# A change to a kernel

A Trainium2 kernel in raw Bass. Each change is traced through the code before it is run; then its result is given, and at the end why.

## The inputs

From the reference program:

~~~python
D_MODEL = 1024
BATCH = 1
SEQ = 256
DEPTH = 2
N_MIXERS = 4
HEAD_DIM = 64
N_HEADS = D_MODEL // HEAD_DIM
ROT_DIM = HEAD_DIM // 4
ROPE_THETA = 500000.0
Q_BLOCK = 128
DIL_CONFIGS = ((128, 1), (512, 4), (2048, 16))
N_HEADS_DIL = 8
DIL_GROUP_WIDTH = N_HEADS_DIL * HEAD_DIM
DIL_IN_WIDTH = len(DIL_CONFIGS) * 3 * DIL_GROUP_WIDTH
IDX_HEADS = 8
IDX_DIM = 64
TOPK_TOKENS = 256
DSA_IN_WIDTH = 3 * D_MODEL + IDX_HEADS * IDX_DIM + IDX_DIM + IDX_HEADS
MOBA_BLOCK = 256
MOBA_TOPK = 3
MOBA_Q_CHUNK = 32
D_FF = 4 * D_MODEL
PLE_DIM = 256
EPS = 1e-6
GRID_W = 64
CTX_LEN = 256
ROPE_THETA_2 = 10000.0
N_MOD = 6
MLA_HEADS = 8
MLA_NOPE = 64
MLA_ROPE = 32
MLA_V = 64
MLA_Q_RANK = 384
MLA_KV_RANK = 256
POOL_WINDOWS = (2, 4, 8, 16)
POOL_WIDTH = 512
POOL_GROUP = POOL_WIDTH // len(POOL_WINDOWS)
MIX0_IN = MLA_Q_RANK + MLA_KV_RANK + MLA_ROPE + POOL_WIDTH
MIX0_OUT = MLA_HEADS * MLA_V + POOL_WIDTH
GQA_HEADS = 8
GQA_KV_HEADS = 2
GQA_HEAD_DIM = 128
D_FF_2 = 2816
CONV_W = 3
def setup_inputs(seed=0):
    out = dict(first_inputs(seed))
    for name, value in second_inputs(seed + 1).items():
        if name != "x":
            out[name + "_2"] = value
    return out
def setup_inputs(seed=0):
    import zlib
    import numpy as np
    out = dict(_drawn_inputs(seed))
    spreads = {}
    factors = {'g_ple': 7.303,
     'ctx_2': 2.94,
     'b_mod_2': 2.848,
     'mla_g_q_2': 8.0,
     'mla_g_kv_2': 8.0,
     'pool_scale_2': 6.97,
     'gqa_g_q_2': 8.0,
     'gqa_g_k_2': 8.0,
     'ffn_conv_b_2': 8.0}
    for name, (base, spread) in spreads.items():
        noise = np.random.default_rng([zlib.crc32(name.encode()), seed]).standard_normal(out[name].shape)
        drawn = base * np.exp(spread * noise) if base else spread * noise
        out[name] = __import__('jax').numpy.asarray(drawn.astype(out[name].dtype))
    for name, factor in factors.items():
        out[name] = (out[name] * factor).astype(out[name].dtype)
    return out
~~~

## The kernel

This version passes the check below. Parts that the changes do not touch are left out, as marked.

~~~python
from contextlib import ExitStack
import concourse.bass as bass
import numpy as np
from concourse import mybir
F32 = mybir.dt.float32
F32R = mybir.dt.float32r
I32 = mybir.dt.int32
ALU = mybir.AluOpType
ACT = mybir.ActivationFunctionType
AX = mybir.AxisListType
P = 128
D = 1024
S = 256
T2 = 2 * S
KD = D // P
# ... lines 16 to 29 left out
SPLIT = 3
# ... lines 31 to 86 left out
    def after(self, family, key=None):
# ... lines 88 to 95 left out
def build(nc, A, out, noted, dry_stop=None):
    C = Counting(noted)
    with ExitStack() as ctx:
        for f in FAMILIES:
            C.sems[f] = ctx.enter_context(nc.semaphore(f))
# ... lines 101 to 104 left out
        def sb(name, shape, dt=F32):
            return ctx.enter_context(nc.sbuf_tensor(name, shape, dt))
# ... lines 107 to 123 left out
        cos1, sin1 = cossin[:, 0, :], cossin[:, 1, :]
# ... lines 125 to 130 left out
        cc = sb("cc", [P, KD, 2])
# ... lines 132 to 135 left out
        ps = ctx.enter_context(nc.psum_tensor("ps", [P, 8, 512], F32))
        def arena(name, shape, off, dt=F32):
            n = int(np.prod(shape[1:])) * 4
            assert off + n <= 65536, (name, off + n)
            return nc.alloc_sbuf_tensor_at(name, shape, dt, offset=HH0 + off)
        K = 1024
        rows = arena("rows", [P, 4, P], 62 * K)
# ... lines 143 to 149 stand in the diff
        sbt = arena("sbt", [P, 2, 384], 24 * K)
        sbe = arena("sbe", [P, 2, 384], 27 * K)
        sbl = arena("sbl", [P, 3, 384], 30 * K)
        sbf = arena("sbf", [P, 3, 384], 35 * K)
        sba = arena("sba", [P, 4, 384], 40 * K)
        o2 = arena("o2", [P, 2, 8, S], 46 * K, F32R)
        qk2 = arena("qk2", [P, 24, S], 0)
# ... lines 157 to 188 left out
        def mod_weights(m):
            n = m["slot"]
            return idle_half[:, 2 + 4 * n:6 + 4 * n, S:T2] if n < 3 else modw[:, n - 3, :, :]
        def mod_sum(st, a):
            if st["i"] < 5:
                return y[:, 4 * a:4 * a + 4, S:T2]
            if st["i"] == 9:
                return last_sums[a][:, :, :]
            return work[:, :, :, :].rearrange("p a b c -> p (a b) c") if a else sq[:, :, :].rearrange("p a (b c) -> p (a b) c", b=2)
# ... lines 198 to 200 left out
        phases = []
        def linear(name, W, nk, cols, T, kind, mode="T", m=P, xin=("u", 0), kmax=8, tok0=0, k0=0, split=True, last=None):
            job = dict(kind="linear", name=name, evac=kind, T=T, mode=mode, m=m, x=xin, tok0=tok0, groups=[])
            for g, (c0, nc_) in enumerate(cols):
# ... lines 205 to 208 left out
                for kn in sizes:
                    ck = dict(job=job, g=g, k=a, kn=kn, C=nc_, src=W[(k0 + a) * P:(k0 + a + kn) * P, c0:c0 + nc_],
# ... lines 211 to 220 left out
        def pairs(c0, n, w=256):
# ... lines 222 to 306 left out
        def jobs_at(name):
            return min((c["r"] for c in chunks if c["job"]["name"] == name), default=len(chunks))
        def unbroken(p, q):
# ... lines 310 to 312 left out
            if "stick_qk" in (p["name"], q["name"]):
                return False
            return all(o["kind"] == "linear" and "stat" not in o and o["evac"] != "gate" for o in between)
# ... lines 316 to 325 stand in the diff
            room = share.get(job["name"], 0)
            if (job.get("stat") or job["name"] == "stick_qk") and ck["g"] + 1 == len(job["groups"]):
# ... lines 328 to 353 stand in the diff
                        place += 1
                    mod_place[place] = st
                    free_at = place
        assert not todo or dry_stop is not None
# ... lines 358 to 404 left out
        gi = 0
# ... lines 406 to 418 left out
        def tail(p, g):
            return bool(p.get("stat")) and g + 1 == len(p["groups"])
        def tail_square(p, j):
            return sq[:, 1, j * S:(j + 1) * S] if p["T"] == S else sq[:, j, :]
        VREADS = {"qk1", "gate", "relu2", "y", "gated", "gated2", "conv", "poolw"}
        group_sem = {}
        for p in phases:
            if p["kind"] == "linear":
                for g in p["groups"]:
# ... lines 428 to 436 stand in the diff
            return [], [s + 2, s + SPLIT] if p["name"] in ("dil_out", "pool_w") else [s + SPLIT]
# ... lines 438 to 466 left out
        latent_bank = next((p["groups"][0][0]["gi"] % 2 * 2 for p in phases if p.get("name") == "uv"), 0)
        entry_i = next((p["i"] for p in phases if p["kind"] == "entry"), None)
# ... lines 469 to 513 left out
        def acc(g, T, cols=None):
            if g["job"]["evac"] == "qk1":
                return ps[:, g["gi"] % 2, :].rearrange("p (j c) -> p j c", j=2)
            b = (g["gi"] % 2) * 2
# ... lines 518 to 525 stand in the diff
                for pair in range(4):
                    for q in range(2):
# ... lines 528 to 585 left out
        def at(family, key=None):
            return C.sems[family], C.after(family, key)
# ... lines 588 to 592 left out
        def _(sp):
            with nc.allow_non_contiguous_dma(reason="small"):
                sp.dma_start(squares[:, 0:2, :], A["const_squares"][:, 0:2 * P].rearrange("p (j c) -> p j c", j=2)).then_inc(loaded["ident"], 16)
                for c in chunks:
                    r = c["r"]
                    for m in mod_dma.get(r, ()):
# ... lines 599 to 602 left out
                        for unit in range(2):
                            c0 = (m["c"] + unit) * 512
# ... lines 605 to 639 left out
        def _(pe):
            def up(family, key=None):
                return C.sems[family], C.raised("tensor", family, key)
# ... lines 643 to 673 left out
                    pe.wait_ge(*at(group_sem[c["gi"] - 2], ("group", c["gi"] - 2)))
# ... lines 675 to 688 left out
            pending = []
# ... lines 690 to 731 left out
                    pe.wait_ge(*at(group_sem[c["gi"] - 2 + t], ("group", c["gi"] - 2 + t)))
# ... lines 733 to 793 left out
            def linear_pe(p):
                T = p["T"]
                idle(p.get("idle", 0))
                for g, grp in enumerate(p["groups"]):
                    for c in grp:
# ... lines 799 to 801 left out
                            pe.wait_ge(*at(group_sem[c["gi"] - 2], ("group", c["gi"] - 2)))
# ... lines 803 to 805 left out
                        if p["mode"] == "T":
# ... lines 807 to 816 left out
                            for n, ((j, c0, m), k) in enumerate(steps):
# ... lines 818 to 821 left out
                                st, en = c["first"] and k == ks[0], c["last"] and k == ks[-1]
# ... lines 823 to 861 left out
                        step = context_step(p, g, grp.index(c))
# ... lines 863 to 880 left out
                        if p["name"] == "stick_v" and g == 1:
# ... lines 882 to 888 left out
                            for q in () if c["first"] else (2, 3, 0, 1):
                                if q == 0:
                                    pe.wait_ge(*at("rstd_ready", 1))
# ... lines 892 to 894 left out
                    if p["name"] == "stick_qk" and g == 0:
                        pe.wait_ge(loaded["more_rows"], 16 * 5)
                        pe.wait_ge(*at("turned_copied", ("ctx", 1)))
# ... lines 898 to 909 left out
                    if p["name"] == "dil_qk0" and g == 2:
                        pe.wait_ge(*at("turned_copied", (p["sums"], "root")))
                    swap_pending()
                    if rotation(p, g):
                        pending.append((p, g))
                if p["i"] + 1 == final_i:
# ... lines 916 to 921 stand in the diff
                        last = mm(ps[:, 4, 0:T], ones, tail_square(p, j), False, j == 1)
# ... lines 923 to 942 left out
            def ple_pe(p, half):
# ... lines 944 to 948 left out
                pe.wait_ge(*at(group_sem[c["gi"] - before], ("group", c["gi"] - before)))
                s = c["s"] % SPLIT
                for g in embedding_banks(p)[2 * half:2 * half + 2]:
                    for j in range(2):
                        o = ps[:, g, j * S:(j + 1) * S]
                        for k in range(2):
                            c0 = k * D + (2 * g + j) * P
# ... lines 956 to 975 left out
            def mod_products(r):
                st = mod_place.get(r)
                if st is None:
                    return
                pe.wait_ge(*at("mod_taken", ("set", st["i"])))
# ... lines 981 to 983 left out
                last.then_inc(*up("mod_added", st["i"]))
            def mod_turn(r):
                st = mod_place.get(r)
                if st is None:
                    return
                pe.wait_ge(*at("mod_rows", st["i"]))
                for j in range(4):
                    last = pe.transpose(ps[:, 6, j * P:(j + 1) * P], modrow[:, j * P:(j + 1) * P], ident)
                last.then_inc(*up("mod_turned", st["i"]))
            def context_turned(q):
                if q == 2:
                    pe.wait_ge(loaded["ctx"], 16)
                for k in (2 * q, 2 * q + 1):
# ... lines 997 to 1015 stand in the diff
                    for sem, value in ended(i):
# ... lines 1017 to 1041 left out
                elif kind == "stick":
# ... lines 1043 to 1055 left out
                    pe.wait_ge(*at("group_read_s", ("group", phases[i - 1]["groups"][0][0]["gi"])))
# ... lines 1057 to 1062 left out
                elif kind == "softmax":
                    units = softmax_units(p["what"])
                    wide = p["what"] == "dil"
                    bank_w = 384 if wide else 512
# ... lines 1067 to 1072 stand in the diff
                                pe.wait_ge(*at("max_ready", (i, n - 2)))
                            if not wide and n >= 4:
                                pe.wait_ge(*at("weights_exp", (i, n - 4)))
                        for j, (_, rhs, col) in enumerate(us[0]["prod"]):
                            width = rhs.shape[-1]
                            c0 = 0
                            while c0 < width:
# ... lines 1080 to 1145 left out
                    ahead = dict(mla=2, dil=1, gqa=4)[p["what"]]
                    for m in range(ahead):
                        if p["what"] == "mla" and m == 1:
                            pool_pe(phases[i - 1])
                            second = phases[i - 2]["groups"][1][0]["gi"]
# ... lines 1151 to 1157 stand in the diff
                    behind_turn = dict(dil={7: (1,)}, mla={15: (6,)}, gqa={14: (0,), 15: (2,)})[p["what"]]
                    behind_attend = dict(dil={}, mla={13: (4,), 14: (7,)}, gqa={13: (1,), 14: (3, 4)})[p["what"]]
                    def banks_left():
                        for n in range(N - 4, N):
                            if wide and n % 2 * 2 == q["groups"][0][0]["gi"] % 2 * 2 and n >= N - 2:
                                pe.wait_ge(*at("max_ready", (i, n)))
                            if not wide and score_bank(p["what"], n) // 2 == q["groups"][0][0]["gi"] % 2:
# ... lines 1165 to 1186 left out
        def _(act):
            def up(family, key=None):
                return C.sems[family], C.raised("scalar", family, key)
            def own():
                return C.sems[C.last["scalar"][0]], C.last["scalar"][1]
            def split_high(s):
                if s >= len(splits):
                    return
                c = splits[s]
                n = c["kn"] * c["C"]
                act.wait_ge(landed[c["r"] % RAW], 16 * (c["r"] // RAW + 1))
                if s >= SPLIT:
                    act.wait_ge(*at("weights_used", s - SPLIT))
                act.wait_ge(*own())
                nc.scalar.activation(whi[:, s % SPLIT, 0:n], raw[:, c["r"] % RAW, 0:n], ACT.Copy).then_inc(
                    *up("weights_high", s))
# ... lines 1203 to 1218 left out
                nc.scalar.activation(small[:, 48:50], ps[:, 5, 0:2 * P].rearrange("p (t c) -> p t c", t=2)[:, :, 0], ACT.Copy).then_inc(
                    *up("turned_copied", (i, "root")))
# ... lines 1221 to 1229 stand in the diff
                nc.scalar.activation(silu[:, 0, :], vec[:, ROW["c_2"]:ROW["c_2"] + 8], ACT.Exp, scale=-1.0).then_inc(
                    *up("scalar_step"))
# ... lines 1232 to 1234 left out
            pending = []
            heads = [0]
            def head_rstd_pending():
                while pending:
# ... lines 1239 to 1245 left out
                    nc.scalar.activation(dst, dst, ACT.Exp, scale=-0.5).then_inc(*up("rstd_ready", ("head", n)))
# ... lines 1247 to 1394 left out
            def evac(p, grp):
# ... lines 1396 to 1415 left out
                elif kind == "v":
                    nt = T // P
                    C_ = c["C"]
# ... lines 1419 to 1424 left out
                    if name in ("stick_v", "stick_w") or name.startswith("dil_v"):
                        c0 = dict(stick_v=g * 512, stick_w=768)[name] if name.startswith("stick") else int(name[-1]) * 512 + g * C_
# ... lines 1427 to 1509 left out
            def mod_rows(r):
                st = mod_place.get(r)
# ... lines 1512 to 1554 left out
            for p in phases:
                kind, i = p["kind"], p["i"]
                early, late = late_splits(p)
# ... lines 1558 to 1565 left out
                if kind == "init":
# ... lines 1567 to 1576 left out
                    act.dma_start(xin[:, 2:4, :], A["ctx_2"][0].rearrange("(t p) d -> p t d", p=P)).then_inc(loaded["ctx"], 16)
# ... lines 1578 to 1586 left out
                    split_high(1)
                    for g in range(4):
                        if g >= 2:
                            act.wait_ge(*at("stat_summed", (1, g - 2)))
                        act.wait_ge(*own())
                        act.wait_ge(*at("normed", ("x", g)))
# ... lines 1593 to 1602 stand in the diff
                    act.wait_ge(*own())
                    nc.scalar.activation(rstd[:, 0:S], lnv[:, 0:S], ACT.Exp, scale=-0.5).then_inc(*up("rstd_ready", 1))
# ... lines 1605 to 1639 left out
                elif kind == "linear":
                    if "sums" in p:
                        rstd_of(p["sums"], S)
# ... lines 1643 to 1649 stand in the diff
                            root_columns(p["sums"])
                        if p.get("stat") and grp[0]["g"] >= 1:
# ... lines 1652 to 1659 left out
                        for c in grp[:-1]:
                            if c["s"]:
                                split_high(c["s"] + SPLIT)
# ... lines 1663 to 1684 stand in the diff
                        latent_behind(p, grp[0]["g"])
                        if p["name"].startswith("ff_out") and grp[0]["g"] == 2:
# ... lines 1687 to 1716 left out
                elif kind == "scale":
                    gate = phases[i - 1]
# ... lines 1719 to 1733 left out
                elif kind == "stick":
                    values = phases[i - 1]["groups"][0]
# ... lines 1736 to 1749 left out
                elif kind == "softmax":
                    units = softmax_units(p["what"])
                    N = len(units)
                    def exp_(u):
# ... lines 1754 to 1756 left out
                        W = u["W"]
# ... lines 1758 to 1766 left out
                    def copy_(u):
                        n = u["n"]
                        W = u["W"]
# ... lines 1770 to 1796 left out
                    step, lag = (2, 1) if p["what"] == "mla" else (1, 3)
                    for u in units[0:step]:
                        exp_(u)
                        if p["what"] == "mla":
                            pool_high(i, u["n"])
                    for n in range(0, N, step):
                        for u in units[n + step:n + 2 * step]:
                            exp_(u)
                        if p["what"] == "mla" and n < 4:
# ... lines 1806 to 1813 stand in the diff
                            high_(units[n - lag])
                    for u in units[N - lag:]:
# ... lines 1816 to 1828 left out
        def _(dve):
            def up(family, key=None):
                return C.sems[family], C.raised("vector", family, key)
            def own():
                return C.sems[C.last["vector"][0]], C.last["vector"][1]
            def split_low(s):
                if s >= len(splits):
                    return
                c = splits[s]
                n = c["kn"] * c["C"]
                dve.wait_ge(*at("weights_high", s))
                dve.wait_ge(*own())
                nc.vector.tensor_tensor(wlo[:, s % SPLIT, 0:n], raw[:, c["r"] % RAW, 0:n], whi[:, s % SPLIT, 0:n].bitcast(F32), ALU.subtract).then_inc(
                    *up("weights_low", s))
# ... lines 1843 to 1958 left out
            def pool_low(t):
# ... lines 1960 to 1962 left out
                nc.vector.scalar_tensor_tensor(ul[:, 4 + t, :], ps[:, 4 + t, :], sc, uh[:, 4 + t, :].bitcast(F32), ALU.mult, ALU.subtract).then_inc(
                    *up("group_read_v", ("pool", t)))
                C.note("group_read_v", ("group", pool_group))
            def first_half_added(p, g):
                l, which = p["mod"]
                for k in (2 * g, 2 * g + 1):
                    for s_, sl in segs(p["T"]):
                        dve.wait_ge(*own())
                        nc.vector.scalar_tensor_tensor(h[:, k, sl], y[:, k, sl], mod_at(l, which, k, s_), h[:, k, sl], ALU.mult, ALU.add).then_inc(
                            *up("vector_step"))
            def angles():
                dve.wait_ge(loaded["pos"], 16)
                dve.wait_ge(loaded["freq"], 16)
                dve.wait_ge(*own())
                nc.vector.tensor_copy(ang[:, :], posi[:, :]).then_inc(*up("vector_step"))
                dve.wait_ge(*own())
                nc.vector.tensor_scalar(ang[:, :], ang[:, :], freq[:, 0:1], None, ALU.mult).then_inc(*up("vector_step"))
                magic = 12582912.0
                c1 = 6.28125
# ... lines 1982 to 1988 stand in the diff
                    dve.wait_ge(*own())
                    nc.vector.tensor_scalar(y[:, 0, 0:S], y[:, 0, 0:S], magic, magic, ALU.add, ALU.subtract).then_inc(
                        *up("vector_step"))
                    dve.wait_ge(*own())
                    nc.vector.scalar_tensor_tensor(t, y[:, 0, 0:S], -c1, ang[:, :], ALU.mult, ALU.add).then_inc(
                        *up("vector_step"))
                    dve.wait_ge(*own())
                    nc.vector.scalar_tensor_tensor(t, y[:, 0, 0:S], -c2, t, ALU.mult, ALU.add).then_inc(
                        *up("vector_step"))
                    dve.wait_ge(*own())
                    nc.vector.scalar_tensor_tensor(t, y[:, 0, 0:S], -c3, t, ALU.mult, ALU.add).then_inc(
                        *up("vector_step"))
                    dve.wait_ge(*own())
                    nc.vector.tensor_scalar(t, t, off * 2 * np.pi, 3.1415925, ALU.add, ALU.min).then_inc(
                        *up("vector_step"))
                    dve.wait_ge(*own())
                    nc.vector.tensor_scalar(t, t, -3.1415925, None, ALU.max).then_inc(*up("normed", "angles"))
            def conditioning():
                dve.wait_ge(*at("weights_exp", "cond"))
                dve.wait_ge(*own())
                nc.vector.tensor_scalar(silu[:, :, :], silu[:, :, :], 1.0, None, ALU.add).then_inc(*up("vector_step"))
                dve.wait_ge(*own())
                nc.vector.reciprocal(silu[:, :, :], silu[:, :, :]).then_inc(*up("vector_step"))
                gain_q = vec[:, ROW["gqa_g_q"]:ROW["gqa_g_q"] + 1]
                dve.wait_ge(*own())
                nc.vector.tensor_scalar(gain_q, gain_q, P ** -0.5, None, ALU.mult).then_inc(*up("vector_step"))
                for n, name in enumerate(("c_2", "c_ctx_2")):
                    dve.wait_ge(*own())
                    nc.vector.tensor_tensor(cc[:, :, n], vec[:, ROW[name]:ROW[name] + 8], silu[:, n, :], ALU.mult).then_inc(
                        *up("vector_step"))
            pending = []
# ... lines 2020 to 2040 left out
            def rotate_pending():
                while pending:
                    q, g = pending.pop()
                    tile = rotation(q, g)[0]
                    if turned_ahead:
                        turned_ahead.pop()
                    else:
                        turn_pairs(q, g)
                    if q["evac"] in ("qg", "kg"):
                        t, rs = ((tile, y[:, swaps[0] % 2, :].rearrange("p (t c) -> p t c", t=2)) if q["evac"] == "qg"
                                 else (kg[:, :, :], y[:, 2:4, :]))
                        dve.wait_ge(*at("rstd_ready", ("head", swaps[0])))
                        dve.wait_ge(*own())
                        nc.vector.tensor_tensor(t, t, rs, ALU.mult).then_inc(*up("rotated", swaps[0]))
                    swaps[0] += 1
# ... lines 2056 to 2079 left out
            def fold_squares(p, g):
                T = p["T"]
                pair = [sq[:, g % 2, j * S:(j + 1) * S] if T == S else sq[:, j, :] for j in range(2)]
                total = rstd[:, 0:T]
                dve.wait_ge(*at("stat_squares", (p["i"], g)))
                if g >= 1:
                    dve.wait_ge(*own())
                    nc.vector.tensor_tensor(total, total, pair[0], ALU.add).then_inc(*up("vector_step"))
                dve.wait_ge(*own())
                nc.vector.tensor_tensor(total, pair[0] if g == 0 else total, pair[1], ALU.add).then_inc(
                    *up("squares_folded", (p["i"], g)))
# ... lines 2091 to 2143 left out
            def mod_keep(r):
                st = mod_place.get(r)
                if st is None:
                    return
                l, c0, c1, nv = st["l"], st["c0"], st["c1"], len(st["vecs"])
# ... lines 2149 to 2151 left out
                dve.wait_ge(*at("mod_turned", st["i"]))
                for s_ in range(nv):
                    dve.wait_ge(*own())
                    nc.vector.tensor_tensor(dst[:, :, :, s_], sums[:, :, :, s_, 0], base, ALU.add).then_inc(*up("mod_kept", st["i"]))
                for which in (1, 4):
                    if c0 <= 2 * which < c1:
                        scales = modc[:, l, 8 * which:8 * which + 8, 0:nv]
# ... lines 2159 to 2177 stand in the diff
                b = hd % 3
                dve.wait_ge(*at("weights_exp", (stick_i, hd)))
# ... lines 2180 to 2182 left out
                nc.vector.scalar_tensor_tensor(sbf[:, b, :], ps[:, 2 + hd % 4, 0:384], 0.0, sbl[:, b, :], ALU.max, ALU.add).then_inc(
# ... lines 2184 to 2186 left out
                nc.vector.tensor_tensor(f, f, past2, ALU.mult).then_inc(*up("fail_ready", (stick_i, hd)))
            def stick_mask(hd):
# ... lines 2189 to 2191 left out
                nc.vector.scalar_tensor_tensor(a, a, 1.0, past2, ALU.min, ALU.mult).then_inc(*up("masked", (stick_i, hd)))
# ... lines 2193 to 2197 left out
            def stick_scaled(p, g):
# ... lines 2199 to 2201 left out
                nc.vector.scalar_tensor_tensor(
                    (k1 if g % 2 else q1)[:, g // 2 * 2:g // 2 * 2 + 2, :], acc(c, S), 1.0 if g % 2 else HD ** -0.5, root_wide(2), ALU.mult, ALU.mult).then_inc(
# ... lines 2204 to 2222 left out
            for p in phases:
                kind, i = p["kind"], p["i"]
                early, late = late_splits(p)
# ... lines 2226 to 2290 left out
                elif kind in ("join", "scale"):
# ... lines 2292 to 2303 left out
                    def residual_low(k):
                        dve.wait_ge(*at("operand_high", (i, k)))
                        dve.wait_ge(*own())
                        nc.vector.scalar_tensor_tensor(ul[:, k, 0:S], h[:, k, 0:S], gain(p, k, "pre"), uh[:, k, 0:S].bitcast(F32), ALU.mult, ALU.subtract).then_inc(
                            *up("operand_low", (i, k)))
                    if kind == "join":
                        dve.wait_ge(*at("rstd_ready", i - 1))
# ... lines 2311 to 2325 left out
                elif kind == "linear":
                    if p["name"] == "stick_qk":
                        stick_projections(p)
                    for grp in p["groups"] if p["name"] not in ("stick_qk", "stick_w", "dil_w") else ():
                        if p["mode"] == "V":
# ... lines 2331 to 2354 stand in the diff
                        if p["name"] == "dil_qk0" and g == 1:
                            dve.wait_ge(*at("rstd_ready", p["sums"]))
                            for turn in (cos1, sin1):
                                dve.wait_ge(*own())
                                nc.vector.tensor_tensor(turn, turn, rstd[:, 0:S], ALU.mult).then_inc(*up("vector_step"))
                        if p["evac"] == "gate":
# ... lines 2361 to 2403 left out
                elif kind == "softmax":
                    units = softmax_units(p["what"])
                    N = len(units)
                    def max_(u):
# ... lines 2408 to 2411 left out
                        if u["mask"] is not None:
# ... lines 2413 to 2418 left out
                            nc.vector.tensor_tensor_reduce(
                                thirds(pr[:, n % 4, 0:W]), ps[:, bank:bank + 2, 0:384] if t > 1 else ps[:, bank, 0:384],
                                thirds(masks[:, u["mask"]:u["mask"] + W]),
                                -u["scale"], -NEG, ALU.add, ALU.min, accum_out=small[:, b:b + 1]).then_inc(*up("max_ready", (i, n)))
                        else:
                            dve.wait_ge(*own())
                            nc.vector.tensor_reduce(small[:, b:b + 1], ps[:, score_bank(p["what"], n), 0:W], AX.X, ALU.max, negate=True).then_inc(*up("max_ready", (i, n)))
                    def norm_(u):
# ... lines 2427 to 2431 left out
                        nc.vector.tensor_scalar(pr[:, n % 4, 0:W], pr[:, n % 4, 0:W], small[:, 12 + b:13 + b], None, ALU.mult).then_inc(
                            *up("weights_normed", (i, n)))
                    def low_(u):
                        t0 = u["col"] - u["q"] * P
                        dve.wait_ge(*at("operand_high", (i, u["pair"])))
                        dve.wait_ge(*own())
                        nc.vector.tensor_tensor(ul[:, u["opair"], t0:t0 + S], ps[:, 6 + u["pair"] % 2, 0:S], uh[:, u["opair"], t0:t0 + S].bitcast(F32), ALU.subtract).then_inc(
# ... lines 2439 to 2445 stand in the diff
                        for u in units[0:step]:
                            norm_(u)
                            pool_low(u["n"])
                    turned_first = lambda n: p["what"] == "dil" and n % 4 == 1
                    for n in range(0, N, step):
                        for u in units[n + step:n + 2 * step] if not turned_first(n) else ():
# ... lines 2452 to 2459 stand in the diff
                            pool_low(2 + n // 2)
                        if turned_first(n):
                            max_(units[n + 1])
                        if step == 1 and n >= lag and units[n - lag]["ends"]:
                            low_(units[n - lag])
                    for u in units[N - lag:]:
                        if u["ends"]:
                            low_(u)
                elif kind == "final":
                    dve.wait_ge(*at("rstd_ready", i - 1))
                    dve.wait_ge(*at("turned", (i, 7)))
                    for t in range(2):
                        dve.wait_ge(*own())
                        nc.vector.tensor_scalar(xin[:, t, 512:1024], ps[:, output_bank(t, 1), :], small[:, 50 + t:51 + t], None, ALU.mult).then_inc(
# ... lines 2474 to 2494 left out
~~~

## The check

Each version is built for the chip and then run in the instruction-level simulator with its race detector on. The run must end, and the outputs must be finite and agree with the reference within bounds. A version can fail by a data race, a semaphore race, a deadlock, NaN or inf, wrong values, a read of memory that it has not written, or a refusal by the build. The simulator fills memory that was never written with NaN and refuses most reads of bytes that still belong to an earlier tile.

## Change 1, to the kernel above

~~~diff
--- before.py
+++ after.py
@@ -143,7 +143,6 @@
         xin = arena("xin", [P, 4, D], 46 * K)
         posi = arena("posi", [P, S], 40 * K, I32)
         ang = arena("ang", [P, S], 41 * K)
-        turns = arena("turns", [P, 2, S], 42 * K)
         q1 = arena("q1", [P, 8, S], 0)
         k1 = arena("k1", [P, 8, S], 8 * K)
         v1 = arena("v1", [P, 2, D], 16 * K)
@@ -316,10 +315,9 @@
         sets = []
         for a, b in [(n, n + 2) for n in range(0, 16, 2)] + [(16, 20), (20, 24)]:
             sets.append(dict(i=len(sets), l=a // 12, c0=a % 12, c1=a % 12 + b - a, vecs=(0, 1) if b - a == 2 else (0,)))
-        share = dict(stick_v=2, stick_out=1, ff_in0=2, ff_out0=2, dil_qk0=1, dil_v0=1, dil_qk1=1, dil_v1=1,
-                     ff_out1=2, up00=4, down00=4, up01=4, down01=4)
+        share = dict(stick_v=2, stick_qk=2, stick_out=1, ff_in0=1, ff_out0=2, dil_v0=1, dil_v1=1, ff_in1=1, ff_out1=2, up00=4, down00=4, up01=4, down01=4)
         mod_steps, mod_place, mod_dma, mod_tiles = {}, {}, {}, []
-        todo = [(st, c, k) for st in sets for c in range(st["c0"], st["c1"], 2) for k in range(KD)]
+        todo = [(st, c, k, v) for st in sets for c in range(st["c0"], st["c1"], 2) for k in range(KD) for v in st["vecs"]]
         free_at, early = 1, 0
         for ck in chunks:
             r, job = ck["r"], ck["job"]
@@ -328,26 +326,25 @@
                 room = 0
             if r + 1 < len(chunks) and phases[chunks[r + 1]["job"]["i"] - 1]["kind"] in ("stick", "softmax") and chunks[r + 1]["job"] is not job:
                 room = 0
-            if job["name"] == "ff_in0" and ck["g"] not in (1, 4, 7, 9, 12, 14):
-                room = 0
-            if job["name"] == "stick_v" and r > 2:
-                room = 0
-            if job["name"] == "stick_out" and ck["g"] == 2:
+            if job["name"] == "ff_in0" and ck["g"] == 0 or job["name"] == "stick_v" and r > 2 or job["name"] == "stick_qk" and ck["g"] > 1:
                 room = 0
             while room > 0 and todo and r >= free_at and (todo[0][0]["i"] < 5) == (r < jobs_at("mix_p")):
-                st, c, k = todo[0]
-                n = len(mod_tiles)
-                early += st["i"] < 5
-                slot = n % 3 if st["i"] < 5 else 3 + (n - early) % 2
-                earlier = [m for m in mod_tiles if m["slot"] == slot]
-                if earlier and earlier[-1]["r"] == r:
-                    break
+                st, c, k, v = todo[0]
+                if v == 0:
+                    n = len(mod_tiles)
+                    early += st["i"] < 5
+                    slot = n % 3 if st["i"] < 5 else 3 + (n - early) % 2
+                    earlier = [m for m in mod_tiles if m["slot"] == slot]
+                    if earlier and earlier[-1]["r"] == r:
+                        early -= st["i"] < 5
+                        break
+                    m = dict(n=n, set=st, c=c, k=k, slot=slot, nth=len(earlier), earlier=earlier[-1] if earlier else None)
+                    mod_tiles.append(m)
+                    mod_dma.setdefault((earlier[-1]["r"] if earlier else r - 3) + 7, []).append(m)
                 todo.pop(0)
-                m = dict(n=n, set=st, c=c, k=k, slot=slot, nth=len(earlier), earlier=earlier[-1] if earlier else None, r=r)
-                mod_tiles.append(m)
-                mod_steps.setdefault(r, []).append(m)
-                mod_dma.setdefault((earlier[-1]["r"] if earlier else r - 3) + 7, []).append(m)
-                room -= len(st["vecs"])
+                mod_tiles[-1]["r"] = r
+                mod_steps.setdefault(r, []).append((mod_tiles[-1], v))
+                room -= 1
                 if not todo or todo[0][0] is not st:
                     place = r + 2
                     while place + 3 < len(chunks) and not unbroken(chunks[place]["job"], chunks[place + 3]["job"]):
@@ -428,9 +425,13 @@
                     group_sem[g[0]["gi"]] = "group_read_v" if p["evac"] in VREADS else "group_read_s"
                 if p.get("stat") == "y":
                     group_sem[p["groups"][-1][0]["gi"]] = "group_read_s"
+        def behind_tail(p):
+            if p["kind"] != "linear" or not p.get("stat") or len(p["groups"][-1]) > 1:
+                return []
+            return [g[-1]["s"] + SPLIT for g in p["groups"][1 if p["name"] == "dil_out" else 2:3]]
         def late_splits(p):
             if p["kind"] == "linear" and p["name"] == "uv":
-                return [], [g[-1]["s"] + SPLIT for g in p["groups"]]
+                return [], [p["groups"][-1][-1]["s"] + SPLIT]
             if p["kind"] != "linear" or phases[p["i"] + 1]["kind"] in ("linear", "final", "dump", "cnorm"):
                 return [], []
             s = p["groups"][-1][-1]["s"]
@@ -518,8 +519,9 @@
             return ps[:, b:b + 2, 0:T]
         def segs(T):
             return [(s, slice(s * S, (s + 1) * S)) for s in range(T // S)]
+        grouped_bank = max([2 - p["groups"][0][0]["gi"] % 2 * 2 for p in phases if p.get("name") == "gqa_v"], default=0)
         def score_bank(what, n):
-            return (n + (latent_bank if what == "mla" else 0)) % 4
+            return (n + (latent_bank if what == "mla" else grouped_bank)) % 4
         def softmax_units(what):
             units = []
             if what == "dil":
@@ -916,6 +918,8 @@
                     output_sums(p)
                 elif p.get("stat"):
                     pe.wait_ge(*at("squares_folded", (p["i"], 2)))
+                    if entry_i is not None and p["i"] == entry_i - 4:
+                        pe.wait_ge(*at("rstd_ready", "ctx"))
                     mm(ps[:, 4, 0:T], ones, rstd[:, 0:T], True, False)
                     for j in range(2):
                         pe.wait_ge(*at("stat_squares", (p["i"], "tile", j)))
@@ -997,19 +1001,19 @@
                     for t in range(2):
                         last = pe.transpose(ps[:, 4 + q, (k % 2) * S + t * P:(k % 2) * S + (t + 1) * P], xin[:, 2 + t, k * P:(k + 1) * P], ident)
                 last.then_inc(*up("turned", ("ctx", q)))
-            def last_linear(i):
+            def last_linear(i, what):
                 if swaps[0]:
                     pe.wait_ge(*at("rotated", swaps[0] - 1))
                 latent = phases[i - 1]["evac"] == "poolw"
                 p = phases[i - 2] if latent or phases[i - 1]["name"] == "dil_w" else phases[i - 1]
-                for grp in p["groups"][0:1] if latent else p["groups"][-2:]:
+                for grp in p["groups"][0:1] if latent else p["groups"][-2:] if what != "gqa" else ():
                         pe.wait_ge(*at(group_sem[grp[0]["gi"]], ("group", grp[0]["gi"])))
             for p in phases:
                 kind, i = p["kind"], p["i"]
                 if kind not in ("linear", "cnorm"):
                     swap_pending()
                 if kind == "softmax":
-                    last_linear(i)
+                    last_linear(i, p["what"])
                 elif kind == "stick":
                     pass
                 elif kind not in ("apply", "join", "scale", "entry", "cnorm"):
@@ -1067,6 +1071,9 @@
                     heads_of = 2 if p["what"] != "gqa" else 1
                     def scores(m):
                         us = units[m * heads_of:(m + 1) * heads_of]
+                        if p["what"] == "gqa" and m == 2:
+                            values = phases[i - 1]["groups"][0][0]["gi"]
+                            pe.wait_ge(*at(group_sem[values], ("group", values)))
                         for u in us:
                             n = u["n"]
                             if wide and n >= 2:
@@ -1151,7 +1158,7 @@
                             pe.wait_ge(*at(group_sem[second], ("group", second)))
                         scores(m)
                     if wide:
-                        pe.wait_ge(*at("mod_kept", 3))
+                        pe.wait_ge(*at("mod_kept", max(st["i"] for r, st in mod_place.items() if r < jobs_at("dil_out"))))
                         last_values(0, 3)
                     q = phases[i + 1]
                     before_turn = dict(dil={7: (0,)}, mla={15: (5,)}, gqa={})[p["what"]]
@@ -1221,9 +1228,9 @@
             def angles():
                 act.wait_ge(*at("normed", "angles"))
                 act.wait_ge(*own())
-                nc.scalar.activation(sin1, turns[:, 0, :], ACT.Sin).then_inc(*up("scalar_step"))
-                act.wait_ge(*own())
-                nc.scalar.activation(cos1, turns[:, 1, :], ACT.Sin).then_inc(*up("scalar_step"))
+                nc.scalar.activation(sin1, sin1, ACT.Sin).then_inc(*up("scalar_step"))
+                act.wait_ge(*own())
+                nc.scalar.activation(cos1, cos1, ACT.Sin).then_inc(*up("scalar_step"))
                 nc.scalar.preload_act_table_set("natural_log_exp_and_others")
             def conditioning_exp():
                 act.wait_ge(*own())
@@ -1593,10 +1600,11 @@
                         nc.scalar.activation(sq[:, g % 2, :].rearrange("p (t c) -> p t c", t=2), h[:, 2 * g:2 * g + 2, 0:S], ACT.Square).then_inc(*up("stat_squares", (1, g)))
                         if g == 1:
                             split_high(2)
+                            split_high(3)
+                            split_high(4)
                     act.wait_ge(*at("turned", "rows"))
                     act.wait_ge(*own())
                     nc.scalar.activation(vec[:, 16:at_row], ps[:, 5, S + 16:S + at_row], ACT.Copy).then_inc(*up("moved", "rows"))
-                    split_high(3)
                     act.wait_ge(*at("stat_summed", (1, 3)))
                     act.wait_ge(*own())
                     nc.scalar.activation(lnv[:, 0:S], ps[:, 4, 0:S], ACT.Ln, scale=1.0 / D, bias=small[:, 40:41]).then_inc(*up("scalar_step"))
@@ -1643,7 +1651,6 @@
                     if p["name"] == "stick_v":
                         conditioning_exp()
                     if p["name"] == "stick_qk":
-                        angles()
                         stick_projections(p)
                     for grp in p["groups"] if p["name"] not in ("stick_qk", "stick_w", "dil_w") else ():
                         if p["name"] == "dil_qk0" and grp[0]["g"] == 2:
@@ -1663,22 +1670,25 @@
                             mod_rows(c["r"] - 1)
                             context_part(context_step(p, c["g"], grp.index(c)))
                         latent_ahead(p, grp[0]["g"])
-                        already = bool(pending) or (p["evac"] == "gate" and grp[-1]["s"] + SPLIT not in early + late)
-                        if p["evac"] == "gate" and already:
+                        already = bool(pending) or (
+                            (p["evac"] == "gate" or p["name"] == "uv" and grp[0]["g"] == 0) and grp[-1]["s"] + SPLIT not in early + late)
+                        if (p["evac"] == "gate" or p["name"] == "uv") and already:
                             split_high(grp[-1]["s"] + SPLIT)
                         evac(p, grp)
-                        if already and p["evac"] != "gate":
+                        if already and p["evac"] != "gate" and p["name"] != "uv":
                             split_high(grp[-1]["s"] + SPLIT)
                         head_rstd_pending()
                         if p["evac"] in ("qg", "kg"):
                             pending.append((p, grp[0]["g"]))
                         elif rotation(p, grp[0]["g"]):
                             heads[0] += 1
+                        if p["name"] == "ff_out0" and grp[0]["g"] == 1:
+                            angles()
                         mod_rows(grp[-1]["r"] - 1)
                         if p["name"] == "stick_v" and grp[0]["g"] == 1:
                             for q in (2, 3, 0, 1):
                                 context_copied(q)
-                        if not already and grp[-1]["s"] + SPLIT not in early + late:
+                        if not already and grp[-1]["s"] + SPLIT not in early + late and grp[-1]["s"] > 1:
                             split_high(grp[-1]["s"] + SPLIT)
                         if p["evac"] == "gate":
                             context_part(context_step(p, grp[0]["g"], 0))
@@ -1806,8 +1816,6 @@
                             pool_high(i, 2 + n // 2)
                         for u in units[n:n + step]:
                             copy_(u)
-                        if p["what"] == "mla" and n == 4:
-                            split_high(phases[i + 1]["groups"][0][0]["s"])
                         if p["what"] == "dil" and n == 2:
                             last_values_copied()
                         if n >= lag and units[n - lag]["ends"]:
@@ -1982,7 +1990,7 @@
                 c2 = float(np.float32(2 * np.pi - c1))
                 c3 = 2 * np.pi - c1 - c2
                 for n, off in enumerate((0.0, 0.25)):
-                    t = turns[:, n, :]
+                    t = (sin1, cos1)[n]
                     dve.wait_ge(*own())
                     nc.vector.tensor_scalar(y[:, 0, 0:S], ang[:, :], 1 / (2 * np.pi), off, ALU.mult, ALU.add).then_inc(
                         *up("vector_step"))
@@ -2159,19 +2167,18 @@
                         dve.wait_ge(*own())
                         nc.vector.tensor_scalar(scales, scales, 1.0, None, ALU.add).then_inc(*up("mod_kept", st["i"]))
             def mod_scaled(r):
-                for m in mod_steps.get(r, ()):
+                for m, v in mod_steps.get(r, ()):
                     k, st = m["k"], m["set"]
                     if k == 0 and m["c"] == st["c0"] and st["i"] > 0:
                         dve.wait_ge(*at("mod_added", st["i"] - 1))
                     dve.wait_ge(mod_landed[m["slot"]], 32 * (m["nth"] + 1))
-                    for v in st["vecs"]:
-                        total = mod_sum(st, v if len(st["vecs"]) == 2 else (m["c"] - st["c0"]) // 2)
-                        dve.wait_ge(*own())
-                        if k == 0:
-                            nc.vector.tensor_scalar(total, mod_weights(m), cc[:, k, v:v + 1], None, ALU.mult).then_inc(*up("mod_taken", m["n"]))
-                        else:
-                            nc.vector.scalar_tensor_tensor(total, mod_weights(m), cc[:, k, v:v + 1], total, ALU.mult, ALU.add).then_inc(
-                                *up("mod_taken", m["n"]))
+                    total = mod_sum(st, v if len(st["vecs"]) == 2 else (m["c"] - st["c0"]) // 2)
+                    dve.wait_ge(*own())
+                    if k == 0:
+                        nc.vector.tensor_scalar(total, mod_weights(m), cc[:, k, v:v + 1], None, ALU.mult).then_inc(*up("mod_taken", m["n"]))
+                    else:
+                        nc.vector.scalar_tensor_tensor(total, mod_weights(m), cc[:, k, v:v + 1], total, ALU.mult, ALU.add).then_inc(
+                            *up("mod_taken", m["n"]))
                     C.note("mod_taken", ("set", st["i"]))
             past2 = squares[:, 7:8, :].to_broadcast([P, 2, P])
             def stick_fail(hd):
@@ -2331,24 +2338,31 @@
                             rotate_pending()
                         if p["evac"] == "gated2" and tail(p, grp[0]["g"]):
                             first_half_added(p, grp[0]["g"])
+                        if tail(p, grp[0]["g"]) and len(grp) > 1:
+                            fold_squares(p, grp[0]["g"] - 1)
                         for c in grp[:-1]:
                             split_low(c["s"] + SPLIT)
-                            if c["r"] == 0:
-                                angles()
-                                conditioning()
                             mod_keep(c["r"] - 3)
                             mod_scaled(c["r"])
                             context_part(context_step(p, c["g"], grp.index(c)))
                         g = grp[0]["g"]
-                        if tail(p, g):
+                        if tail(p, g) and len(grp) == 1:
                             fold_squares(p, g - 1)
                         evac(p, grp)
+                        for s in behind_tail(p) if tail(p, g) else ():
+                            if s not in early + late:
+                                split_low(s)
                         if p["evac"] == "qg":
                             turn_ahead()
                         if p.get("stat") and 1 <= g and not tail(p, g):
                             fold_squares(p, g - 1)
-                        if grp[-1]["s"] + SPLIT not in early + late:
+                        if p["evac"] == "qk2" and (p["name"] != "dil_qk0" or g > 1):
+                            rotate_pending()
+                        if grp[-1]["s"] + SPLIT not in early + late + behind_tail(p):
                             split_low(grp[-1]["s"] + SPLIT)
+                        if grp[-1]["r"] == 1:
+                            angles()
+                            conditioning()
                         mod_keep(grp[-1]["r"] - 3)
                         if p["evac"] != "qk2":
                             mod_scaled(grp[-1]["r"])
@@ -2439,7 +2453,7 @@
                             *up("operand_low", (i, u["pair"])))
                     if units[0]["mask"] is not None:
                         dve.wait_ge(loaded["arena"], p["arena_value"])
-                    step, lag = (2, 3) if p["what"] == "mla" else (1, 4)
+                    step, lag = (2, 3) if p["what"] == "mla" else (1, 5)
                     for u in units[0:step]:
                         max_(u)
                     if p["what"] == "mla":
@@ -2452,8 +2466,6 @@
                             max_(u)
                         for u in units[n:n + step] if p["what"] != "mla" or n else ():
                             norm_(u)
-                        if p["what"] == "mla" and n == 4:
-                            split_low(phases[i + 1]["groups"][0][0]["s"])
                         if step == 2 and n >= lag and units[n - lag]["ends"]:
                             low_(units[n - lag])
                         if p["what"] == "mla" and n < 4:
~~~

### Trace

1. The hunks in order.
 - `turns` goes; the angles now live in `sin1` and `cos1`.
 - `share` is re-dealt and a mod tile is split per vector `v`.
 - `behind_tail` is new, and uv `late_splits` shrinks to its last group.
 - gqa score banks shift by `grouped_bank`.
 - PE gains a wait on `rstd_ready "ctx"`.
 - `last_linear` is relaxed for gqa, and `scores(2)` gains a wait.
 - The dil `mod_kept` wait is generalised.
 - ACT angles move to ff_out0 g 1. `split_high(3)` and `split_high(4)` move into the init loop, and the group-end split is gated by `s > 1`.
 - uv g 0 splits before its evacuation, and the mid-softmax splits go on both engines.
 - DVE: `mod_scaled` is per `v`, `fold_squares` is earlier for multi-chunk tails, deferred splits run after the tail, `rotate_pending` is added for qk2, angles and conditioning run after r 1, and lag goes 4 to 5.

2. Angles: who writes `sin1` before ACT reads it? DVE writes `t = (sin1, cos1)[n]` in full by the first `scalar_tensor_tensor(t, ...)`, and the last `max` raises `normed "angles"`, on which ACT waits. ACT then runs Sin in place at ff_out0 g 1. The DVE multiply by `rstd` at dil_qk0 g 1 waits on `rstd_ready` of `p["sums"]`, raised later on ACT than Sin. ACT instructions wait on `own()`, so Sin has completed by then. `ang` (41K) and `posi` (40K) share bytes with `sba`, which belongs to the stick phase. DVE finishes with them after r 1, before that phase.

3. Conditioning: `mod_scaled(1)` reads `cc`. At group end the code runs `if grp[-1]["r"] == 1`, then `mod_keep`, then `mod_scaled`, so `cc` is written first. `free_at` starts at 1, so no step lands on r 0.

4. Mod tiles, first trips. At stick_v r 1, room 2: tile 0 takes v 0 and v 1. At r 2, tile 1 does the same. In a share-1 phase one tile spans two chunks. `earlier[-1]["r"]` is read only when a new tile opens, when the earlier one already has its last r. `mod_taken` for key n is raised twice, as the old loop over `vecs` also did. The `set` note is renewed after each step, so PE waits for the last. Each `v` with k 0 starts its own sum, so neither accumulates on old bytes. The rewind of `early` before `break` keeps `early` the count of the tiles opened for sets 0 to 4.

5. Is the work placed in time? Sets 0 to 4 need 5*8*2 = 80 units before mix_p. The shares cover stick_v, stick_qk, stick_out, ff_in0, ff_out0, dil_v0, dil_v1, ff_in1 and ff_out1. Chunk counts are left out, so the total cannot be formed. Whether `stick_projections` calls `mod_scaled` for stick_qk chunks also lies in left-out lines.

6. The dil wait on the highest set placed before dil_out: could its keep run only in dil_out, after PE waits? `mod_keep` trails by 3 chunks, but placement advances until `chunks[place]` and `chunks[place + 3]` are `unbroken`. A softmax lies between dil_w and dil_out, and `between` must be all linear. The keep therefore precedes the softmax on DVE.

7. uv splits. With one chunk per group, let uv be a and a+1 and pool_w be a+2. Then `mix_out` starts at a+3, formerly split at n 4 of the softmax. Now uv g 0 splits a+3 on ACT before evac, waiting on `weights_used` a, and DVE does the low half after its group. uv g 1 leaves a+4 to pool_w, whose late list is s+2 = a+4 and s+3 = a+5. No index is lost or doubled.

8. `behind_tail`, with groups s0 to s3. g 0 still splits s3, needed by the tail. g 2 (and g 1 for dil_out) defers s5 (s4), which belong to the next phase. After the tail evac they run unless in `late`. dil_out late is s3+2 = s5 and s6, so only s4 runs there. For stick_out, a tile now spans two chunks over three slots, so its DMA position asks little of the deferred low halves.

9. Multi-chunk tail: `fold_squares(p, g-1)` now precedes the splits. It waits on ACT squares of g 2, which ACT issues ahead of its splits for the tail group, so no cycle shows.

10. Lag 5. gqa pair p ends at unit 2p+1, and its low comes at n = 2p+6, after `max_(2p+7)` and `norm_(2p+6)`. PE may need that bank at attend 2p+4. `ahead` is 4, so scores through 2p+7 are out by then. ACT reaches exp 2p+6 after copy 2p+4, whose transpose precedes that attend. For dil, pair p ends at 4p+3 and its low comes at n = 4p+8, needing max 4p+9. The two-unit score step with `ahead` 1 supplies it. Afterwards `units[N - lag:]` takes the last five, with no gap.

11. gqa banks. If gqa_v sits in pair 0, then `grouped_bank` is 2. Units 0 and 1 use banks 2 and 3, units 2 and 3 use banks 0 and 1. `scores(2)` waits on the value group's read. Banks 2 and 3 held group gi-1; if that is a rotated group, `rotated` of the last swap covers its evacuation. `banks_left` goes through `score_bank`, as does the max. The value wait also precedes every attend, since four scores come first.

12. Init splits. `split_high(3)` waits on `weights_used` 0 and `split_high(4)` on `weights_used` 1, now before the squares of x groups 2 and 3. Is that a cycle? It is one if PE sums `stat_squares (1,2)` before chunk 1. Those PE lines are left out. The context transposes in stick_v g 1 wait on `rstd_ready 1` in a later chunk, which fits weights being used ahead of the statistics. The skipped indices match: c 0 skips `split_high(3)`, and the group ending at s 1 skips `split_high(4)`.

13. `rotate_pending` after a qk2 evac: PE calls `swap_pending()` before appending the current group, so group g-1 is swapped after g's matmuls. The DVE append is left out; if it follows in the same way, the wait is met. The guard `g > 1` in dil_qk0 keeps it behind the scaling of `cos1`. The new PE wait on `rstd_ready "ctx"` orders bank 4 after a read; its raise is left out.

14. Weighing: no printed line shows a race or a cycle. The riskiest additions are `split_high(4)` in the init loop, a deadlock if PE takes the statistics first, and the ctx wait. The riskiest new memory access is the gqa score in the other bank pair, closed by `rotated` and the wait at m 2. The forecast is a pass, with deadlock as the main alternative.

Verdict before the run: it passes the check (chance of passing: 66 in 100).

### Result

The version passed the check. It also gave the right result on a Trainium2 chip.

## Why change 1 passed

A near version deadlocked:

~~~text
DeadlockException: Deadlock detected!
simulate(): machine quiescent with 5 timeline(s) still parked — deadlock:
  Core 0: PE waits for DVE, DVE waits for PE.
  Core 0: PE is stuck at I-4126 (EventSemaphore, just before kernel.py:646): mod_kept (Sem132) is 7 and must be >= 9. DVE I-16450 (TensorTensor, kernel.py:2163) would add 1, but comes 312 instructions after I-15977, where DVE is stuck; 14 more instructions would add to it.
  Core 0: DVE is stuck at I-15977 (EventSemaphore, just before kernel.py:2433): scores (Sem116) is 18 and must be >= 19. PE I-4153 (Matmult, kernel.py:646) would add 1, but comes 26 instructions after I-4126, where PE is stuck; 61 more instructions would add to it.
[cut]
~~~

From that version to this one:

~~~diff
--- before.py
+++ after.py
@@ -1159,5 +1159,5 @@
                         scores(m)
                     if wide:
-                        pe.wait_ge(*at("mod_kept", 3))
+                        pe.wait_ge(*at("mod_kept", max(st["i"] for r, st in mod_place.items() if r < jobs_at("dil_out"))))
                         last_values(0, 3)
                     q = phases[i + 1]
~~~

It holds because PE's wait ahead of `last_values(0, 3)` now names the last modulation set placed before `dil_out`: `max(st["i"] for r, st in mod_place.items() if r < jobs_at("dil_out"))`. The change re-deals `share` and counts one unit per vector, which moves the places of the sets.

The near version has the same placement but waits for set 3. `mod_keep` raises `mod_kept` once per vector, and once more where `c0 <= 2 * which < c1`. Set 0 gives 2, set 1 (c 2 to 4) gives 3, set 2 gives 2 and set 3 gives 2, so the totals are 2, 5, 7 and 9. The message has `mod_kept` at 7 with 9 required: sets 0 to 2 are kept and set 3 is not. The raise that is missing, DVE I-16450, comes 312 instructions after I-15977. There DVE waits for `scores` 19, which PE would raise at I-4153, 26 instructions after its own stuck wait I-4126. That is the cycle.

In the kernel before the change, key 3 was protected by the old `share` together with the old count, which took a whole tile of both vectors at a step; under the two that wait was met. The maximum is safe because `place` advances until `unbroken` holds up to `place + 3`, where the keep runs. The deciding rule comes from the code: a wait inside a phase may name only a raise that DVE reaches without this PE's later work.

The trace in hindsight. The forecast was right. Step 6 decided it: it asked whether the chosen set's keep could run only in `dil_out`, and closed this with `unbroken`. It did not ask what key 3 would now do, nor count 7 against 9. 

Step 6 rests on left-out lines for the meaning of `between`; steps 5, 12 and 13 name left-out lines, and step 10 takes the ends of the dil pairs from lines not printed. The pass settles the doubts of steps 5 and 12, the ctx wait and `rotate_pending`, as far as deadlock in the simulator goes. The chip run gave the right result as well.

To carry over. When a change re-deals background work over phases, recompute the semaphore total behind each wait with a fixed key inside a softmax phase, and check that the other engine raises it before it needs this engine's next output.
